# Second block: per-layer-embedding projection split around the feed-forward, its square sums moved to a fixed buffer, residual adds shared with GpSimd, shorter start-up

A Trainium2 kernel in raw Bass, reviewed for correctness before it was run.

## The reference

~~~python
import jax, jax.numpy as jnp
from jax import lax
import numpy as np
import math
D_MODEL = 1024
BATCH = 1
SEQ = 256
DEPTH = 1
CHUNK = 64
N_META = 16
Q_BLOCK = 128
HEAD_DIM = 64
N_HEADS_FOX = 8
N_HEADS_SB = 8
WIDTH_FOX = N_HEADS_FOX * HEAD_DIM
WIDTH_SB = N_HEADS_SB * HEAD_DIM
D_FF = 2816
CONV_WIDTH = 3
EPS = 1e-6
SPLIT_SIZES = (WIDTH_FOX, WIDTH_FOX, WIDTH_FOX, N_HEADS_FOX,
               WIDTH_SB, WIDTH_SB, WIDTH_SB, D_MODEL, D_MODEL)
PROJ_WIDTH = sum(SPLIT_SIZES)
SPLIT_POINTS = tuple(sum(SPLIT_SIZES[:i + 1]) for i in range(len(SPLIT_SIZES) - 1))
def rms_norm(x, g):
    xf = x.astype(jnp.float32)
    y = xf * lax.rsqrt(jnp.mean(xf * xf, axis=-1, keepdims=True) + EPS)
    return (y * g.astype(jnp.float32)).astype(x.dtype)
def _split_heads(t, n_heads):
    b, l, _ = t.shape
    return t.reshape(b, l, n_heads, HEAD_DIM).transpose(0, 2, 1, 3)
def _merge_heads(t):
    b, h, l, d = t.shape
    return t.transpose(0, 2, 1, 3).reshape(b, l, h * d)
def forgetting_attention(q, k, v, log_f):
    seq_len = q.shape[2]
    scale = HEAD_DIM ** -0.5
    c = jnp.cumsum(log_f, axis=-1)
    outs = []
    for start in range(0, seq_len, Q_BLOCK):
        end = min(start + Q_BLOCK, seq_len)
        s = jnp.einsum('bhqd,bhkd->bhqk', q[:, :, start:end], k[:, :, :end],
                       preferred_element_type=jnp.float32) * scale
        s = s + c[:, :, start:end, None] - c[:, :, None, :end]
        t_pos = jnp.arange(start, end)[:, None]
        s_pos = jnp.arange(end)[None, :]
        s = jnp.where(s_pos <= t_pos, s, -jnp.inf)
        p = jax.nn.softmax(s, axis=-1)
        outs.append(jnp.einsum('bhqk,bhkd->bhqd', p.astype(v.dtype), v[:, :, :end]))
    return jnp.concatenate(outs, axis=2)
def stick_breaking_attention(q, k, v):
    seq_len = q.shape[2]
    scale = HEAD_DIM ** -0.5
    outs = []
    for start in range(0, seq_len, Q_BLOCK):
        end = min(start + Q_BLOCK, seq_len)
        z = jnp.einsum('bhqd,bhkd->bhqk', q[:, :, start:end], k[:, :, :end],
                       preferred_element_type=jnp.float32) * scale
        t_pos = jnp.arange(start, end)[:, None]
        s_pos = jnp.arange(end)[None, :]
        causal = s_pos < t_pos
        log_keep = jnp.where(causal, jax.nn.log_sigmoid(-z), 0.0)
        later = lax.cumsum(log_keep, axis=3, reverse=True) - log_keep
        a = jnp.where(causal, jnp.exp(jax.nn.log_sigmoid(z) + later), 0.0)
        outs.append(jnp.einsum('bhqk,bhkd->bhqd', a.astype(v.dtype), v[:, :, :end]))
    return jnp.concatenate(outs, axis=2)
def causal_depthwise_conv(u, w, b):
    seq_len = u.shape[1]
    up = jnp.pad(u, ((0, 0), (CONV_WIDTH - 1, 0), (0, 0)))
    out = b.astype(u.dtype)
    for i in range(CONV_WIDTH):
        out = out + w[i] * up[:, i:i + seq_len]
    return out
def first_inputs(seed: int = 0) -> dict:
    key = jax.random.key(seed)
    ks = jax.random.split(key, 13)
    x = jax.random.normal(ks[0], (BATCH, SEQ, D_MODEL), jnp.float32)
    meta_tokens = jax.random.normal(ks[1], (N_META, D_MODEL), jnp.float32)
    norm_gains = 1.0 + 0.05 * jax.random.normal(ks[2], (DEPTH, 4, D_MODEL), jnp.float32)
    w_in = jax.random.normal(ks[3], (DEPTH, D_MODEL, PROJ_WIDTH), jnp.float32) * D_MODEL ** -0.5
    b_forget = jax.random.uniform(ks[4], (DEPTH, N_HEADS_FOX), jnp.float32, minval=1.0, maxval=6.0)
    w_o_fox = jax.random.normal(ks[5], (DEPTH, WIDTH_FOX, D_MODEL), jnp.float32) * WIDTH_FOX ** -0.5
    w_o_sb = jax.random.normal(ks[6], (DEPTH, WIDTH_SB, D_MODEL), jnp.float32) * WIDTH_SB ** -0.5
    w_out = jax.random.normal(ks[7], (DEPTH, D_MODEL, D_MODEL), jnp.float32) * D_MODEL ** -0.5
    w_up = jax.random.normal(ks[8], (DEPTH, D_MODEL, 2 * D_FF), jnp.float32) * D_MODEL ** -0.5
    conv_w = jax.random.normal(ks[9], (DEPTH, CONV_WIDTH, 2 * D_FF), jnp.float32) * CONV_WIDTH ** -0.5
    conv_b = 0.02 * jax.random.normal(ks[10], (DEPTH, 2 * D_FF), jnp.float32)
    w_down = jax.random.normal(ks[11], (DEPTH, D_FF, D_MODEL), jnp.float32) * D_FF ** -0.5
    return {"x": x, "meta_tokens": meta_tokens, "norm_gains": norm_gains, "w_in": w_in,
            "b_forget": b_forget, "w_o_fox": w_o_fox, "w_o_sb": w_o_sb, "w_out": w_out,
            "w_up": w_up, "conv_w": conv_w, "conv_b": conv_b, "w_down": w_down}
def first_block(x, meta_tokens, norm_gains, w_in, b_forget, w_o_fox, w_o_sb, w_out,
              w_up, conv_w, conv_b, w_down):
    batch = x.shape[0]
    meta = jnp.broadcast_to(meta_tokens[None].astype(x.dtype), (batch, N_META, D_MODEL))
    h = jnp.concatenate([meta, x], axis=1)
    for layer in range(DEPTH):
        xn = rms_norm(h, norm_gains[layer, 0])
        proj = xn @ w_in[layer]
        q_a, k_a, v_a, f_a, q_b, k_b, v_b, g_a, g_b = jnp.split(proj, SPLIT_POINTS, axis=-1)
        log_f = jax.nn.log_sigmoid((f_a + b_forget[layer]).astype(jnp.float32))
        o_a = forgetting_attention(_split_heads(q_a, N_HEADS_FOX), _split_heads(k_a, N_HEADS_FOX),
                                   _split_heads(v_a, N_HEADS_FOX), log_f.transpose(0, 2, 1))
        o_b = stick_breaking_attention(_split_heads(q_b, N_HEADS_SB), _split_heads(k_b, N_HEADS_SB),
                                       _split_heads(v_b, N_HEADS_SB))
        y_a = _merge_heads(o_a) @ w_o_fox[layer]
        y_b = _merge_heads(o_b) @ w_o_sb[layer]
        mixed = (jax.nn.sigmoid(g_a) * y_a + jax.nn.sigmoid(g_b) * y_b) @ w_out[layer]
        h = h + rms_norm(mixed, norm_gains[layer, 1])
        xn = rms_norm(h, norm_gains[layer, 2])
        u = causal_depthwise_conv(xn @ w_up[layer], conv_w[layer], conv_b[layer])
        u_gate, u_val = jnp.split(u, 2, axis=-1)
        ffn = (jax.nn.gelu(u_gate, approximate=True) * u_val) @ w_down[layer]
        h = h + rms_norm(ffn, norm_gains[layer, 3])
    return h[:, N_META:]
PLE_DIM = 256
N_DIFF_HEADS = 8
DIFF_HEAD_DIM = 64
DIFF_V_DIM = 2 * DIFF_HEAD_DIM
N_RET_HEADS = 4
RET_KEY_DIM = 128
RET_VAL_DIM = 2 * RET_KEY_DIM
D_FF_2 = 4 * D_MODEL
RET_CHUNK = 128
DIFF_QK_W = N_DIFF_HEADS * 2 * DIFF_HEAD_DIM
DIFF_V_W = N_DIFF_HEADS * DIFF_V_DIM
RET_QK_W = N_RET_HEADS * RET_KEY_DIM
RET_V_W = N_RET_HEADS * RET_VAL_DIM
IN_SPLITS = (DIFF_QK_W, DIFF_QK_W, DIFF_V_W,
             RET_QK_W, RET_QK_W, RET_V_W, RET_V_W,
             D_MODEL, D_MODEL)
D_IN = sum(IN_SPLITS)
def rms_norm_2(x, g):
    xf = x.astype(jnp.float32)
    y = xf * lax.rsqrt(jnp.mean(xf * xf, axis=-1, keepdims=True) + EPS)
    return (y * g.astype(jnp.float32)).astype(x.dtype)
def alibi_slopes(n_heads):
    return 2.0 ** (-8.0 * jnp.arange(1, n_heads + 1, dtype=jnp.float32) / n_heads)
def diff_attention(q, k, v, lam):
    B, S, H, _, d = q.shape
    e = v.shape[-1]
    n_blocks = S // Q_BLOCK
    scale = d ** -0.5
    kpos = jnp.arange(S)
    slopes = alibi_slopes(H)[:, None, None, None]
    def block(i):
        start = i * Q_BLOCK
        qb = lax.dynamic_slice_in_dim(q, start, Q_BLOCK, axis=1)
        s = jnp.einsum('bqhcd,bkhcd->bhcqk', qb, k).astype(jnp.float32) * scale
        qpos = start + jnp.arange(Q_BLOCK)
        dist = (qpos[:, None] - kpos[None, :]).astype(jnp.float32)
        logits = jnp.where(dist >= 0, s - slopes * dist, -jnp.inf)
        probs = jax.nn.softmax(logits, axis=-1)
        a = probs[:, :, 0] - lam * probs[:, :, 1]
        return jnp.einsum('bhqk,bkhe->bqhe', a.astype(v.dtype), v)
    out = lax.map(block, jnp.arange(n_blocks))
    return out.transpose(1, 0, 2, 3, 4).reshape(B, S, H, e)
def retention(q, k, v):
    B, S, H, dk = q.shape
    dv = v.shape[-1]
    C = RET_CHUNK
    n_chunks = S // C
    dt = q.dtype
    log_gamma = jnp.log(1.0 - 2.0 ** (-5.0 - jnp.arange(H, dtype=jnp.float32)))
    pos = jnp.arange(C, dtype=jnp.float32)
    rel = pos[:, None] - pos[None, :]
    decay_intra = jnp.where(rel >= 0, jnp.exp(log_gamma[:, None, None] * rel), 0.0).astype(dt)
    q_decay = jnp.exp(log_gamma[None, :] * (pos[:, None] + 1.0)).astype(dt)
    k_decay = jnp.exp(log_gamma[:, None] * (C - 1.0 - pos[None, :])).astype(dt)
    chunk_decay = jnp.exp(log_gamma * C).astype(dt)
    k = k * (dk ** -0.5)
    to_chunks = lambda t: t.reshape(B, n_chunks, C, H, t.shape[-1]).transpose(1, 0, 2, 3, 4)
    qc, kc, vc = to_chunks(q), to_chunks(k), to_chunks(v)
    def step(R, inp):
        qi, ki, vi = inp
        s = jnp.einsum('bnhk,bmhk->bhnm', qi, ki) * decay_intra
        intra = jnp.einsum('bhnm,bmhv->bnhv', s, vi)
        cross = jnp.einsum('bnhk,bhkv->bnhv', qi, R) * q_decay[None, :, :, None]
        R_new = R * chunk_decay[None, :, None, None] + jnp.einsum('bmhk,bmhv,hm->bhkv', ki, vi, k_decay)
        return R_new, intra + cross
    R0 = jnp.zeros((B, H, dk, dv), dt)
    _, out = lax.scan(step, R0, (qc, kc, vc))
    return out.transpose(1, 0, 2, 3, 4).reshape(B, S, H, dv)
def second_inputs(seed: int = 0) -> dict:
    key = jax.random.key(seed)
    ks = jax.random.split(key, 24)
    f32 = jnp.float32
    nrm = lambda k, shape, s: (jax.random.normal(k, shape, f32) * s)
    gain = lambda k, shape: 1.0 + 0.02 * jax.random.normal(k, shape, f32)
    L = DEPTH
    return {
        "x": nrm(ks[0], (BATCH, SEQ, D_MODEL), 1.0),
        "p": nrm(ks[1], (DEPTH, BATCH, SEQ, PLE_DIM), 1.0),
        "g_mix": gain(ks[2], (L, D_MODEL)),
        "w_in": nrm(ks[3], (L, D_MODEL, D_IN), D_MODEL ** -0.5),
        "lam_q1": nrm(ks[4], (L, DIFF_HEAD_DIM), 0.1),
        "lam_k1": nrm(ks[5], (L, DIFF_HEAD_DIM), 0.1),
        "lam_q2": nrm(ks[6], (L, DIFF_HEAD_DIM), 0.1),
        "lam_k2": nrm(ks[7], (L, DIFF_HEAD_DIM), 0.1),
        "g_diff_sub": gain(ks[8], (L, DIFF_V_DIM)),
        "g_ret_sub": gain(ks[9], (L, N_RET_HEADS, RET_VAL_DIM)),
        "w_branch_diff": nrm(ks[10], (L, DIFF_V_W, D_MODEL), DIFF_V_W ** -0.5),
        "w_branch_ret": nrm(ks[11], (L, RET_V_W, D_MODEL), RET_V_W ** -0.5),
        "w_out": nrm(ks[12], (L, D_MODEL, D_MODEL), D_MODEL ** -0.5),
        "g_mlp": gain(ks[13], (L, D_MODEL)),
        "w_ff1": nrm(ks[14], (L, D_MODEL, D_FF_2), D_MODEL ** -0.5),
        "w_ff2": nrm(ks[15], (L, D_FF_2, D_MODEL), D_FF_2 ** -0.5),
        "g_ple": gain(ks[16], (L, D_MODEL)),
        "w_ple_gate": nrm(ks[17], (L, D_MODEL, D_MODEL), D_MODEL ** -0.5),
        "w_ple": nrm(ks[18], (L, PLE_DIM, D_MODEL), PLE_DIM ** -0.5),
        "g_final": gain(ks[19], (D_MODEL,)),
    }
def second_block(x, p, g_mix, w_in, lam_q1, lam_k1, lam_q2, lam_k2, g_diff_sub, g_ret_sub,
              w_branch_diff, w_branch_ret, w_out, g_mlp, w_ff1, w_ff2, g_ple, w_ple_gate,
              w_ple, g_final):
    B, S, _ = x.shape
    split_idx = list(np.cumsum(IN_SPLITS)[:-1])
    for i in range(DEPTH):
        h = rms_norm_2(x, g_mix[i])
        proj = h @ w_in[i]
        qa, ka, va, qr, kr, vr, gr, gate_a, gate_r = jnp.split(proj, split_idx, axis=-1)
        lam_init = 0.8 - 0.6 * math.exp(-0.3 * i)
        lam = (jnp.exp(jnp.sum(lam_q1[i] * lam_k1[i]).astype(jnp.float32))
               - jnp.exp(jnp.sum(lam_q2[i] * lam_k2[i]).astype(jnp.float32)) + lam_init)
        qa = qa.reshape(B, S, N_DIFF_HEADS, 2, DIFF_HEAD_DIM)
        ka = ka.reshape(B, S, N_DIFF_HEADS, 2, DIFF_HEAD_DIM)
        va = va.reshape(B, S, N_DIFF_HEADS, DIFF_V_DIM)
        ya = diff_attention(qa, ka, va, lam)
        ya = (rms_norm_2(ya, g_diff_sub[i]) * (1.0 - lam_init)).reshape(B, S, DIFF_V_W)
        qr = qr.reshape(B, S, N_RET_HEADS, RET_KEY_DIM)
        kr = kr.reshape(B, S, N_RET_HEADS, RET_KEY_DIM)
        vr = vr.reshape(B, S, N_RET_HEADS, RET_VAL_DIM)
        yr = rms_norm_2(retention(qr, kr, vr), g_ret_sub[i]).reshape(B, S, RET_V_W)
        yr = jax.nn.silu(gr) * yr
        mixed = (jax.nn.sigmoid(gate_a) * (ya @ w_branch_diff[i])
                 + jax.nn.sigmoid(gate_r) * (yr @ w_branch_ret[i]))
        x = x + mixed @ w_out[i]
        h2 = rms_norm_2(x, g_mlp[i])
        x = x + jnp.square(jax.nn.relu(h2 @ w_ff1[i])) @ w_ff2[i]
        gate_p = jax.nn.sigmoid(rms_norm_2(x, g_ple[i]) @ w_ple_gate[i])
        x = x + gate_p * (p[i] @ w_ple[i])
    return rms_norm_2(x, g_final)
def setup_inputs(seed=0):
    out = dict(first_inputs(seed))
    for name, value in second_inputs(seed + 1).items():
        if name != "x":
            out[name + "_2"] = value
    return out
def reference(
    x, meta_tokens, norm_gains, w_in, b_forget, w_o_fox, w_o_sb, w_out, w_up, conv_w, conv_b,
    w_down, p_2, g_mix_2, w_in_2, lam_q1_2, lam_k1_2, lam_q2_2, lam_k2_2, g_diff_sub_2,
    g_ret_sub_2, w_branch_diff_2, w_branch_ret_2, w_out_2, g_mlp_2, w_ff1_2, w_ff2_2, g_ple_2,
    w_ple_gate_2, w_ple_2, g_final_2,
):
    x = first_block(
        x, meta_tokens, norm_gains, w_in, b_forget, w_o_fox, w_o_sb, w_out, w_up, conv_w,
        conv_b, w_down,
    )
    return second_block(
        x, p_2, g_mix_2, w_in_2, lam_q1_2, lam_k1_2, lam_q2_2, lam_k2_2, g_diff_sub_2,
        g_ret_sub_2, w_branch_diff_2, w_branch_ret_2, w_out_2, g_mlp_2, w_ff1_2, w_ff2_2,
        g_ple_2, w_ple_gate_2, w_ple_2, g_final_2,
    )
_drawn_inputs = setup_inputs
def setup_inputs(seed=0):
    import zlib
    import numpy as np
    out = dict(_drawn_inputs(seed))
    spreads = {}
    factors = {'conv_b': 3.039,
     'g_mix_2': 5.298,
     'lam_q1_2': 200.0,
     'lam_k1_2': 5.993,
     'lam_q2_2': 40.84,
     'lam_k2_2': 23.877,
     'g_diff_sub_2': 190.3,
     'g_ret_sub_2': 37.996,
     'g_mlp_2': 13.837,
     'g_ple_2': 200.0,
     'w_ple_gate_2': 31.568,
     'p_2': 8.0,
     'w_ple_2': 8.0}
    for name, (base, spread) in spreads.items():
        noise = np.random.default_rng([zlib.crc32(name.encode()), seed]).standard_normal(out[name].shape)
        drawn = base * np.exp(spread * noise) if base else spread * noise
        out[name] = __import__('jax').numpy.asarray(drawn.astype(out[name].dtype))
    for name, factor in factors.items():
        out[name] = (out[name] * factor).astype(out[name].dtype)
    return out
~~~

## The kernel before

This version passed the check below.

Parts that the change does not touch are left out, as marked.

~~~python
from contextlib import ExitStack
import numpy as np
import concourse.bass as bass
from concourse import mybir
P = 128
F32 = mybir.dt.float32
F32R = mybir.dt.float32r
ALU = mybir.AluOpType
ACT = mybir.ActivationFunctionType
AX = mybir.AxisListType
EXP_SET = "natural_log_exp_and_others"
SIG_SET = "sigmoid_and_others"
GELU_SET = "gelu_apprx_tanh_and_others"
NM = 16
L = 272
T0 = 14
LQ = L - T0
S = 256
KT = 8
FF1 = 22
FF2 = 32
EPS = 1e-6
NEG = -3.0e38
BIG = 2.0 ** 108
LAG1, LAG2 = 1, 2
WARM = 10
N_BLOCKS = (8 + 4) + (8 + 4) + 1 + 16 + 8 + 8 + 3 * FF1 + (16 + 8) + (8 + 8) + 8 + 16 + 16 + 8 + 2 * FF2 + 2 + 8
class Queue:
    def __init__(self, engine, sem):
        self.e, self.sem, self.n, self.seen = engine, sem, 0, {}
    def wait(self, *tokens):
        for sem, value in tokens:
            if self.seen.get(sem.name, 0) < value:
                self.seen[sem.name] = value
                self.e.wait_ge(sem, value)
    def do(self, fn, *tokens, signal=True):
        self.wait(*tokens)
        if not signal:
            fn(self.e)
            return None
        self.n += 1
        fn(self.e).then_inc(self.sem, 1)
        return (self.sem, self.n)
    def raw(self, fn):
        fn(self.e)
class Slots:
    def __init__(self, bufs):
        self.bufs, self.at, self.readers = list(bufs), 0, {}
    def take(self):
        i = self.at % len(self.bufs)
        self.at += 1
        return self.bufs[i], self.readers.get(i, ()), i
    def give(self, i, *tokens):
        self.readers[i] = tokens
def program(nc, wts, xT, cst, fcst, lamv, pT, out):
    ctx = ExitStack()
    with ctx:
        def sb(name, shape, dt=F32):
            return ctx.enter_context(nc.sbuf_tensor(name, shape, dt))
        def sem(name):
            return ctx.enter_context(nc.semaphore(name))
        NRAW, NHL = 4, 4
        raw = sb("raw", [P, NRAW, 1024])
        wh = sb("wh", [P, NHL, 1024], F32R)
        wl = sb("wl", [P, NHL, 1024], F32R)
        hT = sb("hT", [P, KT, L])
        xnh = sb("xnh", [P, KT, L], F32R)
        xnl = sb("xnl", [P, KT, L], F32R)
        a1h = sb("a1h", [P, KT, LQ], F32R)
        a1l = sb("a1l", [P, KT, LQ], F32R)
        a2h = sb("a2h", [P, KT, S], F32R)
        a2l = sb("a2l", [P, KT, S], F32R)
        qk = sb("qk", [P, 16, L])
        va = sb("va", [P, 12, 512])
        gt = sb("gt", [P, 16, LQ])
        gr = sb("gr", [P, KT, S])
        work = sb("work", [P, 8, 416])
        tmpb = sb("tmpb", [P, 6, L])
# ... lines 79 to 88 left out
        bank = [ctx.enter_context(nc.psum_tensor(f"bank{i}", [P, 512], F32)) for i in range(8)]
        s_raw = [sem(f"s_raw{i}") for i in range(NRAW)]
        s_in = [sem(f"s_in{i}") for i in range(6)]
        s_out = sem("s_out")
        pe, act, dve = Queue(nc.tensor, sem("s_pe")), Queue(nc.scalar, sem("s_act")), Queue(nc.vector, sem("s_dve"))
        pool, sp = Queue(nc.gpsimd, sem("s_pool")), Queue(nc.sync, sem("s_sp"))
        ident = csb[:, C_IDENT:C_IDENT + 128]
        ones = onesb[:, :]
        negu = csb[:, C_NEGU:C_NEGU + 128]
        negone = csb[:, C_NEG1:C_NEG1 + 128]
# ... lines 99 to 101 left out
        mmask = csb[:, C_MMASK:C_MMASK + 128]
        def load_in(i, dst, src):
            sp.raw(lambda e: e.dma_start(dst, src).then_inc(s_in[i], 16))
            return (s_in[i], 16)
        stream = {"loaded": 0, "split": 0, "token": {}, "read": {}, "freed": {}}
        def load_block(i):
            s = i % NRAW
            if i >= NRAW:
                sp.wait(*stream["read"][i - NRAW])
            sp.raw(lambda e: e.dma_start(raw[:, s, :], wts[i]).then_inc(s_raw[s], 16))
            stream["loaded"] = i + 1
        def split_block(i):
            while stream["loaded"] <= i:
                load_block(stream["loaded"])
# ... lines 116 to 136 left out
        cursor = {"block": 0}
        def next_block():
            i = cursor["block"]
            cursor["block"] += 1
            return (*block(i), i)
        def mm(o, lhsT, rhs, start, stop, *tokens, signal=False):
            return pe.do(lambda e: e.matmul(o, lhsT, rhs, start=start, stop=stop, skip_group_check=True),
                         *tokens, signal=signal)
        background, held = [], set()
        IN_FLIGHT = 4
# ... lines 147 to 162 left out
        def use_all_banks(tokens_by_bank):
# ... lines 164 to 166 left out
            return order
        def project(xh, xl, ks, o, wh_, wl_, xtok, wtok, kx=None, start=True, stop=True, extra=()):
            for n, k in enumerate(ks):
                x = kx[n] if kx else n
# ... lines 171 to 177 left out
            return t
        def split_act(src, hi, lo, tok, free=()):
            th = act.do(lambda e: e.activation(hi, src, ACT.Copy), tok, *free)
            tl = dve.do(lambda e: e.tensor_tensor(lo, src, hi.bitcast(F32), ALU.subtract), tok, th, *free)
# ... lines 182 to 184 left out
        t_x = [load_in(0, hT[:, 0:4, :], xT[0:4].rearrange("k p t -> p k t")),
               load_in(5, hT[:, 4:8, :], xT[4:8].rearrange("k p t -> p k t"))]
        t_x = [t_x[k // 4] for k in range(KT)]
        t_col = load_in(2, ccol[:, :], fcst)
        for i in range(NRAW):
            load_block(i)
        t_cst = load_in(1, csb[:, :], cst)
        t_lam = load_in(3, lamb[:, :, :], lamv)
        eps = ccol[:, COL_EPS:COL_EPS + 1]
        sq = Slots(range(2))
        tmp = Slots(range(6))
        rbuf = Slots(range(2))
        def square_sum(src, tok, b, n, first, last, btok=()):
            _, free, i = sq.take()
            t = act.do(lambda e: e.activation(sqb[:, i, 0:n], src, ACT.Square), *tok, *free)
            tm = mm(b, ones, sqb[:, i, 0:n], first, last, t, t_ones, *btok, signal=True)
            sq.give(i, tm)
            return tm
        def rsqrt(b, n, width, tok, set_name=None):
            _, free, i = rbuf.take()
            if set_name:
                act.raw(lambda e: e.preload_act_table_set(EXP_SET))
# ... lines 207 to 210 left out
        def normalise(src, r, tr, gcol, n, hi, lo, toks, free=()):
            done, before = [], None
            for k in range(KT + 1):
                now = None
                if k < KT:
                    _, tfree, i = tmp.take()
                    t = dve.do(lambda e, k=k, i=i: e.scalar_tensor_tensor(
                        tmpb[:, i, 0:n], src(k), ccol[:, gcol + k:gcol + k + 1], r, ALU.mult, ALU.mult),
                        tr, t_col, toks[k], *tfree)
                    th = act.do(lambda e, k=k, i=i: e.activation(hi(k), tmpb[:, i, 0:n], ACT.Copy), t, *free)
                    now = (k, i, t, th)
                if before:
# ... lines 223 to 225 left out
                    tmp.give(i, tl)
                    done.append(tl)
                before = now
            return done
        def norm_all(src, gcol, n, hi, lo, toks, free, load_set=True, b=None, summed=None):
            if summed is None:
                b_, bfree, bi = main.take()
                b = bank[b_][:, 0:n]
                for k in range(KT):
                    tm = square_sum(src(k), [toks[k]], b, n, k == 0, k == KT - 1, bfree if k == 0 else ())
                r, tl1, tr, ri = rsqrt(b, n, 1024, tm, load_set)
                main.give(bi, tl1)
            else:
                r, tl1, tr, ri = rsqrt(b, n, 1024, summed, load_set)
            done = normalise(src, r, tr, gcol, n, hi, lo, toks, free)
            rbuf.give(ri, (dve.sem, dve.n))
            return done, tl1
        XH = lambda n0, n1: (lambda k: xnh[:, k, n0:n1])
        XL = lambda n0, n1: (lambda k: xnl[:, k, n0:n1])
        hk = lambda k: hT[:, k, :]
        for i in range(WARM):
            mm(bank[1][:, 0:128], ones, ones, True, True, t_ones)
        b_, _, bi_ = main.take()
        for k in range(KT):
            x2 = qk[:, k, :]
            if k % 2:
                t = dve.do(lambda e, k=k, x2=x2: e.tensor_tensor(x2, hk(k), hk(k), ALU.mult), t_x[k])
            else:
                t = act.do(lambda e, k=k, x2=x2: e.activation(x2, hk(k), ACT.Square), t_x[k])
            tm = mm(bank[b_][:, 0:L], ones, x2, k == 0, k == KT - 1, t, signal=True)
        split_block(0)
        split_block(1)
        xn_tok, tl1 = norm_all(hk, COL_G0, L, XH(0, L), XL(0, L), t_x, (), load_set=None, b=bank[b_][:, 0:L], summed=tm)
        main.give(bi_, tl1)
        ready = []
        def group(g, n0, n1, ring):
            i0 = cursor["block"]
            wt = block(i0)[2]
            cursor["block"] += g
            got = [ring.take() for _ in range(g)]
            xh, xl = XH(n0, n1), XL(n0, n1)
            for k in range(KT):
                for j in range(g):
                    s_ = (i0 + j) % NHL
                    h, l = wh[:, s_, k * 128:(k + 1) * 128], wl[:, s_, k * 128:(k + 1) * 128]
                    o = bank[got[j][0]][:, 0:n1 - n0]
                    mm(o, h, xh(k), k == 0, False, stream["token"][i0 + j], xn_tok[k], *(got[j][1] if k == 0 else ()))
                    mm(o, h, xl(k), False, False)
                    t = mm(o, l, xh(k), False, k == KT - 1, signal=k == KT - 1)
                    if k == KT - 1:
                        stream["freed"][i0 + j] = t
                        ready.append((o, t, got[j][2]))
        def tile(n0, n1, ring, skip=None):
            if ready:
                return ready.pop(0)
            h, l, wt, i = next_block()
            b, bfree, bi = ring.take()
            if bi == skip:
                b, bfree, bi = ring.take()
            o = bank[b][:, 0:n1 - n0]
            t = project(XH(n0, n1), XL(n0, n1), range(KT), o, h, l, xn_tok, wt, extra=bfree)
            stream["freed"][i] = t
            return o, t, bi
        def out_tile(n0, n1, evac):
            o, t, bi = tile(n0, n1, main)
            toks = evac(o, t)
            main.give(bi, *toks)
            pump()
            return toks[-1]
        def copy_to(dst, scale=None, eng="act"):
            def evac(o, t):
                if eng == "act":
                    if scale is None:
                        return [act.do(lambda e: e.activation(dst, o, ACT.Copy), t)]
                    return [act.do(lambda e: e.activation(dst, o, ACT.Copy, scale=scale), t)]
                if scale is None:
                    return [dve.do(lambda e: e.tensor_copy(dst, o), t)]
                return [dve.do(lambda e: e.tensor_scalar(dst, o, scale, None, ALU.mult), t)]
            return evac
        def values(chunks, pieces, dst):
            got = [main.take() for _ in chunks]
            for q in range(4):
                h, l, wt, i = next_block()
                for kk in range(2):
                    k = 2 * q + kk
                    mh, ml = h[:, kk * 512:kk * 512 + 512], l[:, kk * 512:kk * 512 + 512]
                    for c, (c0, rows) in enumerate(chunks):
                        o = bank[got[c][0]][:, 0:512]
                        sh, sl = xnh[:, k, c0:c0 + 128], xnl[:, k, c0:c0 + 128]
                        mm(o, sh, mh, k == 0, False, wt, xn_tok[k], *(got[c][1] if k == 0 else ()))
                        mm(o, sh, ml, False, False)
                        t = mm(o, sl, mh, False, k == KT - 1, signal=True)
                    pump()
                stream["freed"][i] = t
            toks = []
            for c, (c0, rows) in enumerate(chunks):
                t1 = dve.do(lambda e, c=c, rows=rows: e.tensor_copy(dst(c)[0:rows, :], bank[got[c][0]][0:rows, 0:512]), t)
                main.give(got[c][2], t1)
                toks.append(t1)
            return toks
        CH1 = [(0, NM), (NM, 128), (NM + 128, 128)]
# ... lines 327 to 329 left out
        B_S, B_T, B_O = (3, 4), (5, 6), 7
# ... lines 331 to 529 left out
        g_tok = [out_tile(T0, L, copy_to(gt[:, m, :], None, "act" if m % 2 else "dve")) for m in range(16)]
        xn_read = (pe.sem, pe.n)
        drain_background()
        act.raw(lambda e: e.preload_act_table_set(SIG_SET))
# ... lines 534 to 539 left out
        gate_tok = gates(LQ)
        main = use_all_banks({0: main.readers.get(0, ()), 1: main.readers.get(1, ()), 2: main.readers.get(2, ()),
                              3: free_s[0], 4: free_s[1], 5: free_t[0], 6: free_t[1], 7: free_o["t"]})
        def mix(m, n, oa, ob, ta, tb):
            _, f1, i1 = tmp.take()
            _, f2, i2 = tmp.take()
            x1, x2 = tmpb[:, i1, 0:n], tmpb[:, i2, 0:n]
            t1 = dve.do(lambda e: e.tensor_tensor(x1, oa, gt[:, m, 0:n], ALU.mult), ta, gate_tok[m], *f1)
            t2 = dve.do(lambda e: e.tensor_tensor(x2, ob, gt[:, 8 + m, 0:n], ALU.mult), tb, *f2)
            t3 = pool.do(lambda e: e.tensor_tensor(x1, x1, x2, ALU.add), t1, t2)
            def split():
                th, tl = split_act(x1, xnh[:, m, 0:n], xnl[:, m, 0:n], t3, (xn_read,))
                tmp.give(i1, tl)
                tmp.give(i2, t3)
                mix_tok.append(tl)
            late.append(split)
            return t1, t2
        late = []
# ... lines 558 to 560 left out
        mix_tok = []
        A1H, A1L = (lambda k: a1h[:, k, :]), (lambda k: a1l[:, k, :])
        for m in range(8):
            h, l, wt, i = next_block()
            ba, fa, ia = main.take()
            bb, fb, ib = main.take()
            oa, ob = bank[ba][:, 0:LQ], bank[bb][:, 0:LQ]
            tb = project(A1H, A1L, range(4, 8), ob, h, l, o_tok, wt, kx=[4, 5, 6, 7], extra=fb)
            ta = project(A1H, A1L, range(0, 4), oa, h, l, o_tok, wt, kx=[0, 1, 2, 3], extra=fa)
            stream["freed"][i] = ta
            do_late()
            t1, t2 = mix(m, LQ, oa, ob, ta, tb)
            main.give(ia, t1)
            main.give(ib, t2)
        do_late()
        xn_tok = mix_tok
        act.raw(lambda e: e.preload_act_table_set(EXP_SET))
        bs, fs, is_ = main.take()
        ssb = bank[bs]
        mt_tok = []
        group(3, 0, LQ, main)
        for m in range(8):
            o, t, bi = tile(0, LQ, main, is_)
            tc = dve.do(lambda e, o=o, m=m: e.tensor_copy(qk[:, m, 0:LQ], o), t)
            if m:
                tm = square_sum(qk[:, m - 1, 0:LQ], [mt_tok[m - 1]], ssb[:, 0:LQ], LQ, m == 1, False, fs)
            mt_tok.append(tc)
            main.give(bi, tc)
        xn_read = t
        tm = square_sum(qk[:, 7, 0:LQ], [mt_tok[7]], ssb[:, 0:LQ], LQ, False, True)
        r, tl1, tr, ri = rsqrt(ssb[:, 0:LQ], LQ, 1024, tm)
        main.give(is_, tl1)
        def add_normed(src, r, tr, gcol, toks, n0, n1):
            b_, bfree, bi = main.take()
            b = bank[b_][:, 0:n1 - n0]
            done = []
            for k in range(KT):
                _, tfree, i = tmp.take()
                x = tmpb[:, i, 0:n1 - n0]
                t = dve.do(lambda e, k=k, x=x: e.scalar_tensor_tensor(
                    x, src(k), ccol[:, gcol + k:gcol + k + 1], r, ALU.mult, ALU.mult), tr, toks[k], *tfree)
                t = dve.do(lambda e, k=k, x=x: e.tensor_tensor(
                    hT[:, k, n0:n1], hT[:, k, n0:n1], x, ALU.add), t)
                tmp.give(i, t)
                done.append(t)
                tm = square_sum(hT[:, k, n0:n1], [t], b, n1 - n0, k == 0, k == KT - 1, bfree if k == 0 else ())
            return done, b, tm, bi
        h_tok, b, tm, bi = add_normed(lambda k: qk[:, k, 0:LQ], r, tr, COL_G1, mt_tok, T0, L)
        rbuf.give(ri, h_tok[-1])
        xn_tok, tl1 = norm_all(lambda k: hT[:, k, T0:L], COL_G2, LQ, XH(0, LQ), XL(0, LQ), h_tok, (xn_read,),
                               load_set=None, b=b, summed=tm)
        main.give(bi, tl1)
        act.raw(lambda e: e.preload_act_table_set(GELU_SET))
        readers = {i: main.readers.get(i, ()) for i in range(8)}
        def ffn(n_tiles, lag, up, get_z):
            for step in range(n_tiles + lag):
                if step < n_tiles:
                    up(step)
                j = step - lag + 1
                if j <= 0:
                    continue
                zh, zl, tz, give = get_z(j - 1)
                h, l, wt, i = next_block()
                for m in range(8):
                    o = bank[4 + m // 2][:, (m % 2) * S:(m % 2) * S + S]
                    extra = readers[4 + m // 2] if j == 1 and m % 2 == 0 else ()
                    a, c = h[:, m * 128:(m + 1) * 128], l[:, m * 128:(m + 1) * 128]
                    mm(o, a, zh, j == 1 and m % 2 == 0, False, wt, tz, *extra)
                    mm(o, a, zl, False, False)
                    t = mm(o, c, zh, False, j == n_tiles, signal=(m == 7 or j == n_tiles))
                    if j == n_tiles:
                        down_tok.append(t)
                stream["freed"][i] = t
                give(t)
        upb = Slots(range(4))
        for i in range(4):
            upb.give(i, *readers[i])
        zs = Slots(range(4))
        zinfo = {}
        def up_tile(n0, n1):
            return tile(n0, n1, upb)
        def conv_up(j):
            pieces = []
            for half in range(2):
                o, t, bi = up_tile(0, LQ)
                c = COL_CONV + 4 * (half * FF1 + j)
                _, f, i = tmp.take()
                x = tmpb[:, i, 0:S]
                t1 = act.do(lambda e, o=o, x=x, c=c: e.activation(x, o[:, 2:2 + S], ACT.Identity,
                                                                  bias=ccol[:, c + 3:c + 4], scale=ccol[:, c + 2:c + 3]), t, *f)
                for s in (1, 0):
                    t1 = dve.do(lambda e, o=o, x=x, c=c, s=s: e.scalar_tensor_tensor(
                        x, o[:, s:s + S], ccol[:, c + s:c + s + 1], x, ALU.mult, ALU.add), t1)
                upb.give(bi, t1)
                pieces.append((x, t1, i))
            (g, tg, ig), (v, tv, iv) = pieces
            t2 = act.do(lambda e: e.activation(g, g, ACT.Gelu_apprx_tanh), tg)
            t3 = dve.do(lambda e: e.tensor_tensor(v, g, v, ALU.mult), t2, tv)
            _, zf, zi = zs.take()
            zh, zl = a2h[:, zi, :], a2l[:, zi, :]
            th, tl = split_act(v, zh, zl, t3, zf)
            tmp.give(ig, t3)
            tmp.give(iv, tl)
            zinfo[j] = (zh, zl, tl, lambda t, zi=zi: zs.give(zi, t))
        down_tok = []
        group(3, 0, LQ, upb)
        ffn(FF1, LAG1, conv_up, lambda j: zinfo[j])
        xn_read = (pe.sem, pe.n)
        act.raw(lambda e: e.preload_act_table_set(EXP_SET))
        FD = lambda m: bank[4 + m // 2][:, (m % 2) * S:(m % 2) * S + S]
        main = Slots(range(4))
        for i in range(4):
            main.give(i, *upb.readers.get(i, ()))
# ... lines 674 to 707 left out
        CK = ((0, 128), (128, 384))
# ... lines 709 to 802 left out
        def ret_head(h):
# ... lines 804 to 818 left out
            for j in range(2):
                v = lambda c, j=j: va[:, 4 + 2 * (h // 2) + c, (h % 2) * 256 + j * 128:(h % 2) * 256 + (j + 1) * 128]
                mm(o[:, j * S:j * S + S], v(0), p[:, 0:256], j == 0, False, t1, *vr_tok, *free_o[par])
                t2 = mm(o[:, j * S + 128:j * S + S], v(1), p[:, 256:384], False, j == 1, signal=True)
            wfree[4 * par] = (t2,)
            yr = qk[:, 2 * h:2 * h + 2, 0:S]
            t3 = dve.do(lambda e: e.tensor_copy(yr, o[:, 0:512].rearrange("p (j n) -> p j n", j=2)), t2, ya_tok[2 * h + 1])
            free_o[par] = (t3,)
            held.difference_update([("w", par), ("o", par)])
            ts = [act.do(lambda e, j=j: e.activation(qk[:, 8 + 2 * h + j, 0:S], qk[:, 2 * h + j, 0:S], ACT.Square), t3)
                  for j in range(2)]
            yield from pause(2)
            yield from hold("t")
            ssb = bank[B_T2][:, 0:S]
            for j in range(2):
                tm = mm(ssb, ones, qk[:, 8 + 2 * h + j, 0:S], j == 0, j == 1, ts[j], *free_t[0], signal=True)
            r, t4, tr, ri = rsqrt(ssb, S, 256, tm)
            free_t[0] = (t4,)
            for j in range(2):
                g = COL_GRET + 2 * h + j
                t5 = dve.do(lambda e, j=j, g=g: e.scalar_tensor_tensor(
                    qk[:, 2 * h + j, 0:S], qk[:, 2 * h + j, 0:S], ccol[:, g:g + 1], r, ALU.mult, ALU.mult), tr)
                yr_tok[2 * h + j] = t5
            rbuf.give(ri, t5)
            held.remove("t")
        def silu(m):
            _, f, i = tmp.take()
            x = tmpb[:, i, 0:S]
            t1 = act.do(lambda e: e.activation(x, gr[:, m, :], ACT.Sigmoid), gr_tok[m], *f)
            t2 = dve.do(lambda e: e.tensor_tensor(gr[:, m, :], gr[:, m, :], qk[:, m, 0:S], ALU.mult), t1, yr_tok[m])
            t3 = dve.do(lambda e: e.tensor_tensor(x, x, gr[:, m, :], ALU.mult), t1, t2)
            yield
            th, tl = split_act(x, a2h[:, m, :], a2l[:, m, :], t3)
            tmp.give(i, tl)
            yr_tok[m] = tl
        background += [ret_head(h) for h in range(4)]
        gr_tok = [out_tile(0, S, copy_to(gr[:, m, :], None, "act" if m % 2 else "dve")) for m in range(8)]
        drain_background()
        act.raw(lambda e: e.preload_act_table_set(SIG_SET))
        background += [silu(m) for m in range(8)]
        def sigmoid_to(dst):
            return lambda o, t: [act.do(lambda e: e.activation(dst, o, ACT.Sigmoid), t)]
        g_tok = [out_tile(0, S, sigmoid_to(gt[:, m, 0:S])) for m in range(16)]
        gate_tok = {m: g_tok[8 + m] for m in range(8)}
        xn_read = (pe.sem, pe.n)
        drain_background()
        main = use_all_banks({0: main.readers.get(0, ()), 1: main.readers.get(1, ()), 2: main.readers.get(2, ()),
                              3: free_s[0], 4: free_s[1], 5: free_t[0], 6: free_o[0], 7: free_o[1]})
        mix_tok = []
        A1 = (lambda k: a1h[:, k, 0:S]), (lambda k: a1l[:, k, 0:S])
        A2 = (lambda k: a2h[:, k, :]), (lambda k: a2l[:, k, :])
        for m in range(8):
            res = []
            for (ah, al), tk in ((A1, ya_tok), (A2, yr_tok)):
                h, l, wt, i = next_block()
                b, bfree, bi = main.take()
                o = bank[b][:, 0:S]
                t = project(ah, al, range(KT), o, h, l, tk, wt, extra=bfree)
                stream["freed"][i] = t
                res.append((o, t, bi))
            (oa, ta, ia), (ob, tb, ib) = res
            do_late()
            t1, t2 = mix(m, S, oa, ob, ta, tb)
            main.give(ia, t1)
            main.give(ib, t2)
        do_late()
        xn_tok = mix_tok
        act.raw(lambda e: e.preload_act_table_set(EXP_SET))
        bs, fs, is_ = main.take()
        ssb = bank[bs][:, 0:S]
        new_tok = []
        group(3, 0, S, main)
        for m in range(8):
            o, t, bi = tile(0, S, main, is_)
            tc = dve.do(lambda e, o=o, m=m: e.tensor_tensor(xk(m), xk(m), o, ALU.add), t)
            if m:
                square_sum(xk(m - 1), [new_tok[m - 1]], ssb, S, m == 1, False, fs)
            new_tok.append(tc)
            main.give(bi, tc)
        xn_read = t
        tm = square_sum(xk(7), [new_tok[7]], ssb, S, False, True)
        xn_tok, tl1 = norm_all(xk, COL_GMLP, S, XH(0, S), XL(0, S), new_tok, (xn_read,), load_set=None, b=ssb, summed=tm)
        main.give(is_, tl1)
        readers = {i: main.readers.get(i, ()) for i in range(8)}
        upb = Slots(range(4))
        for i in range(4):
            upb.give(i, *readers[i])
        zs = Slots(range(4))
        for i in range(4):
            zs.give(i, (pe.sem, pe.n))
        def relu_up(j):
            o, t, bi = up_tile(0, S)
            _, f, i = tmp.take()
            x = tmpb[:, i, 0:S]
            t1 = act.do(lambda e: e.activation(x, o, ACT.Relu), t, *f)
            upb.give(bi, t1)
            t2 = dve.do(lambda e: e.tensor_tensor(x, x, x, ALU.mult), t1)
            _, zf, zi = zs.take()
            zh, zl = a2h[:, zi, :], a2l[:, zi, :]
            th, tl = split_act(x, zh, zl, t2, zf)
            tmp.give(i, tl)
            zinfo[j] = (zh, zl, tl, lambda t, zi=zi: zs.give(zi, t))
        down_tok = []
        group(3, 0, S, upb)
        ffn(FF2, LAG2, relu_up, lambda j: zinfo[j])
        xn_read = (pe.sem, pe.n)
        pp = lambda k: qk[:, 8 + k, 0:S]
        p_f = lambda k: qk[:, k, 0:S]
        t_p = (s_in[4], 16)
        sp.wait(yr_tok[7])
        load_in(4, qk[:, 0:2, 0:S], pT.rearrange("k p t -> p k t"))
        pt = []
        for k in range(2):
            pt.append(split_act(p_f(k), a1h[:, k, 0:S], a1l[:, k, 0:S], t_p, (xn_read,))[1])
        ple_up = Slots(range(4))
        for i in range(4):
            ple_up.give(i, *upb.readers.get(i, ()))
        pp_tok = []
        new_tok = []
        for m in range(8):
            new_tok.append(dve.do(lambda e, m=m: e.tensor_tensor(xk(m), xk(m), FD(m), ALU.add), down_tok[7]))
        bsum = bank[4][:, 0:S]
        for m in range(8):
            if m % 4 == 0:
                h, l, wt, i = next_block()
            b, bfree, bi = ple_up.take()
            o = bank[b][:, 0:S]
            t = project(A1[0], A1[1], [2 * (m % 4), 2 * (m % 4) + 1], o, h, l, pt, wt, kx=[0, 1], extra=bfree)
            if m % 4 == 3:
                stream["freed"][i] = t
            tc = act.do(lambda e, o=o, m=m: e.activation(pp(m), o, ACT.Copy), t)
            ple_up.give(bi, tc)
            pp_tok.append(tc)
            tm = square_sum(xk(m), [new_tok[m]], bsum, S, m == 0, m == KT - 1, (new_tok[7],) if m == 0 else ())
        xn_tok, tl1 = norm_all(xk, COL_GPLE, S, XH(0, S), XL(0, S), new_tok, (xn_read,), load_set=None, b=bsum, summed=tm)
        act.raw(lambda e: e.preload_act_table_set(SIG_SET))
        main = Slots([0, 1, 2, 3, 5, 6, 7])
        for i in range(4):
            main.give(i, *ple_up.readers.get(i, ()))
        for i in (4, 5, 6):
            main.give(i, new_tok[7])
        bsum = bank[4][:, 0:S]
        fin_tok = []
        group(3, 0, S, main)
        for m in range(8):
            o, t, bi = tile(0, S, main)
            _, f, ti = tmp.take()
            x = tmpb[:, ti, 0:S]
            t1 = act.do(lambda e, o=o, x=x: e.activation(x, o, ACT.Sigmoid), t, *f)
            main.give(bi, t1)
            t2 = dve.do(lambda e, x=x, m=m: e.tensor_tensor(x, x, pp(m), ALU.mult), t1, pp_tok[m])
            t3 = dve.do(lambda e, x=x, m=m: e.tensor_tensor(xk(m), xk(m), x, ALU.add), t2)
            tmp.give(ti, t3)
            if m:
                square_sum(xk(m - 1), [fin_tok[m - 1]], bsum, S, m == 1, False, (tl1,))
            fin_tok.append(t3)
        tm = square_sum(xk(7), [fin_tok[7]], bsum, S, False, True)
        r, t4, tr, ri = rsqrt(bsum, S, 1024, tm, True)
        for k in range(KT):
            g = COL_GFIN + k
            t = dve.do(lambda e, k=k, g=g: e.scalar_tensor_tensor(
                xk(k), xk(k), ccol[:, g:g + 1], r, ALU.mult, ALU.mult), tr)
            if k % 2 == 1:
                sp.wait(t)
                sp.raw(lambda e, k=k: e.dma_start(out[k - 1:k + 1].rearrange("k p t -> p k t"),
                                                  hT[:, k - 1:k + 1, NM:L]).then_inc(s_out, 16))
        sp.wait((s_out, 64))
        assert cursor["block"] == N_BLOCKS and stream["loaded"] == N_BLOCKS, (cursor, stream["loaded"], N_BLOCKS)
C_IDENT, C_NEGU, C_NEG1 = 0, 128, 256
C_FMASK = 384
C_DIST = C_FMASK + 416
C_DECAY = C_DIST + 384
C_MMASK = C_DECAY + 4 * 384
C_SEL = C_MMASK + 128
NCST = C_SEL + 8
COL_G0, COL_G1, COL_G2, COL_G3, COL_GMIX, COL_GMLP, COL_GPLE, COL_GFIN = (8 * i for i in range(8))
COL_BF, COL_GDIFF, COL_GRET, COL_EPS = 64, 65, 66, 74
COL_CONV = 75
NCOL = COL_CONV + 4 * 2 * FF1 + 1
def constants():
# ... lines 999 to 1014 left out
    c[0:2, C_MMASK:C_MMASK + 128] = np.tile(np.where(np.arange(NM)[None, :] <= T0 + np.arange(2)[:, None], 0.0, NEG), (1, 8))
    c[0:8, C_SEL:C_SEL + 8] = np.eye(8)
    return c
def kernel(**inputs):
    import concourse.bacc as _bacc
    from concourse.bass_utils import run_bass_kernel_spmd as _run
    a = {k: np.asarray(v) for k, v in inputs.items()}
    def stationary(w):
        k, m = w.shape
        return w.reshape(k // P, P, m // P, P).transpose(2, 1, 0, 3).reshape(m // P, P, k)
    def moving(w):
        return w.reshape(4, 2, P, 512).transpose(0, 2, 1, 3).reshape(4, P, 1024)
    def both(w0, w1):
        return np.stack([stationary(w0), stationary(w1)], 1).reshape(-1, P, 1024)
    w_in = a["w_in"][0]
    at = np.cumsum([0, 512, 512, 512, 8, 512, 512, 512, 1024, 1024])
    qa, ka, v_a, fa, qb, kb, v_b, ga, gb = (w_in[:, s:e] for s, e in zip(at[:-1], at[1:]))
    f_pad = np.concatenate([fa, np.zeros((1024, 120), np.float32)], 1)
    up = stationary(a["w_up"][0])
    down = a["w_down"][0].reshape(FF1, P, 1024)
    ff = []
    for j in range(FF1 + LAG1):
        if j < FF1:
            ff += [up[j], up[FF1 + j]]
        if j >= LAG1:
            ff.append(down[j - LAG1])
    w2 = a["w_in_2"][0]
    at = np.cumsum([0, 1024, 1024, 1024, 512, 512, 1024, 1024, 1024, 1024])
    q2, k2, v2, qr, kr, vr, g_r, g_a2, g_r2 = (w2[:, s:e] for s, e in zip(at[:-1], at[1:]))
    bd, br = stationary(a["w_branch_diff_2"][0]), stationary(a["w_branch_ret_2"][0])
    f1, f2 = stationary(a["w_ff1_2"][0]), a["w_ff2_2"][0].reshape(FF2, P, 1024)
    ff2 = []
    for j in range(FF2 + LAG2):
        if j < FF2:
            ff2.append(f1[j])
        if j >= LAG2:
            ff2.append(f2[j - LAG2])
    wp = a["w_ple_2"][0].reshape(2, P, 2, 4, P).transpose(2, 1, 3, 0, 4).reshape(2, P, 1024)
    wo = np.concatenate([a["w_o_fox"][0], a["w_o_sb"][0]], 0)
    wts = np.concatenate([
        moving(v_b), moving(v_a), stationary(f_pad), both(qb, kb), both(qa, ka),
        stationary(ga), stationary(gb), stationary(wo), stationary(a["w_out"][0]), np.stack(ff),
        moving(v2[:, 0:512]), moving(v2[:, 512:]), both(q2, k2), stationary(qr), stationary(kr),
        moving(vr[:, 0:512]), moving(vr[:, 512:]), stationary(g_r), stationary(g_a2), stationary(g_r2),
        np.stack([x for m in range(8) for x in (bd[m], br[m])]), stationary(a["w_out_2"][0]), np.stack(ff2),
        wp, stationary(a["w_ple_gate_2"][0])], 0)
    assert wts.shape[0] == N_BLOCKS, wts.shape
    tokens = np.concatenate([a["meta_tokens"], a["x"][0]], 0)
    xT = np.ascontiguousarray(tokens.T).reshape(KT, P, L)
    col = lambda g: g.reshape(-1, P).T
    b8 = np.zeros((P, 1), np.float32)
    b8[0:8, 0] = a["b_forget"][0]
    conv = np.concatenate([a["conv_w"][0], a["conv_b"]], 0).reshape(4, 2 * FF1, P).transpose(2, 1, 0).reshape(P, -1)
    ng = a["norm_gains"][0]
    fcst = np.concatenate([
        col(ng[0]), col(ng[1]), col(ng[2]), col(ng[3]), col(a["g_mix_2"][0]), col(a["g_mlp_2"][0]), col(a["g_ple_2"][0]),
        col(a["g_final_2"]), b8, col(a["g_diff_sub_2"][0]), col(a["g_ret_sub_2"][0]), np.full((P, 1), EPS, np.float32),
        conv, np.zeros((P, 1), np.float32)], 1)
    assert fcst.shape[1] == NCOL
    lam = np.stack([a[n][0] for n in ("lam_q1_2", "lam_k1_2", "lam_q2_2", "lam_k2_2")])
    arrays = {
        "wts": wts, "xT": xT, "cst": constants(), "fcst": np.ascontiguousarray(fcst),
        "lamv": np.ascontiguousarray(np.broadcast_to(lam[None], (P, 4, 64))),
        "pT": np.ascontiguousarray(a["p_2"][0, 0].T).reshape(2, P, S),
    }
    nc = _bacc.Bacc("TRN2", target_bir_lowering=False, num_devices=1)
    args = [nc.dram_tensor(f"in_{n}", v.shape, F32, kind="ExternalInput").ap() for n, v in arrays.items()]
    args.append(nc.dram_tensor("out_0", (KT, P, S), F32, kind="ExternalOutput").ap())
    program(nc, *args)
    r = _run(nc, [{f"in_{n}": v for n, v in arrays.items()}], core_ids=[0])
    got = r.results[0]["out_0"]
    return np.ascontiguousarray(got.reshape(1024, S).T)[None]
~~~

## The change

The change takes work off the serial stretches around the second feed-forward. `pT` is loaded and split right after the branch mix, and half of the `w_ple_2` projection is issued between the square sum and the rest of the RMS norm before the feed-forward; the other half stays after the feed-forward, with the weight blocks reordered to match. After the feed-forward, the residual adds start bank by bank, and the squares go straight into the free `qk` rows so that the PE sums them in one run. Smaller items send every second residual add in `add_normed` to GpSimd, cut two warm-up matmuls and drop one early weight split.

~~~diff
--- before.py
+++ after.py
@@ -22,9 +22,9 @@
 EPS = 1e-6
 NEG = -3.0e38
 BIG = 2.0 ** 108
 LAG1, LAG2 = 1, 2
-WARM = 10
+WARM = 8
 N_BLOCKS = (8 + 4) + (8 + 4) + 1 + 16 + 8 + 8 + 3 * FF1 + (16 + 8) + (8 + 8) + 8 + 16 + 16 + 8 + 2 * FF2 + 2 + 8
 class Queue:
     def __init__(self, engine, sem):
         self.e, self.sem, self.n, self.seen = engine, sem, 0, {}
@@ -253,9 +253,8 @@
             else:
                 t = act.do(lambda e, k=k, x2=x2: e.activation(x2, hk(k), ACT.Square), t_x[k])
             tm = mm(bank[b_][:, 0:L], ones, x2, k == 0, k == KT - 1, t, signal=True)
         split_block(0)
-        split_block(1)
         xn_tok, tl1 = norm_all(hk, COL_G0, L, XH(0, L), XL(0, L), t_x, (), load_set=None, b=bank[b_][:, 0:L], summed=tm)
         main.give(bi_, tl1)
         ready = []
         def group(g, n0, n1, ring):
@@ -598,9 +597,9 @@
                 _, tfree, i = tmp.take()
                 x = tmpb[:, i, 0:n1 - n0]
                 t = dve.do(lambda e, k=k, x=x: e.scalar_tensor_tensor(
                     x, src(k), ccol[:, gcol + k:gcol + k + 1], r, ALU.mult, ALU.mult), tr, toks[k], *tfree)
-                t = dve.do(lambda e, k=k, x=x: e.tensor_tensor(
+                t = (pool if k % 2 == 0 else dve).do(lambda e, k=k, x=x: e.tensor_tensor(
                     hT[:, k, n0:n1], hT[:, k, n0:n1], x, ALU.add), t)
                 tmp.give(i, t)
                 done.append(t)
                 tm = square_sum(hT[:, k, n0:n1], [t], b, n1 - n0, k == 0, k == KT - 1, bfree if k == 0 else ())
@@ -882,13 +881,31 @@
             main.give(ia, t1)
             main.give(ib, t2)
         do_late()
         xn_tok = mix_tok
+        mixed = (pe.sem, pe.n)
         act.raw(lambda e: e.preload_act_table_set(EXP_SET))
         bs, fs, is_ = main.take()
         ssb = bank[bs][:, 0:S]
+        pp = lambda k: qk[:, 8 + k, 0:S]
+        sp.wait(yr_tok[7])
+        t_p = load_in(4, qk[:, 0:2, 0:S], pT.rearrange("k p t -> p k t"))
+        pp_tok = []
+        def ple(tiles, ring):
+            for m in tiles:
+                if m % 4 == 0:
+                    h, l, wt, i = next_block()
+                b, bfree, bi = ring.take()
+                o = bank[b][:, 0:S]
+                t = project(A1[0], A1[1], [2 * (m % 4), 2 * (m % 4) + 1], o, h, l, pt, wt, kx=[0, 1], extra=bfree)
+                if m % 4 == 3:
+                    stream["freed"][i] = t
+                tc = act.do(lambda e, o=o, m=m: e.activation(pp(m), o, ACT.Copy), t)
+                ring.give(bi, tc)
+                pp_tok.append(tc)
         new_tok = []
         group(3, 0, S, main)
+        pt = [split_act(qk[:, k, 0:S], a1h[:, k, 0:S], a1l[:, k, 0:S], t_p, (mixed,))[1] for k in range(2)]
         for m in range(8):
             o, t, bi = tile(0, S, main, is_)
             tc = dve.do(lambda e, o=o, m=m: e.tensor_tensor(xk(m), xk(m), o, ALU.add), t)
             if m:
@@ -896,8 +913,14 @@
             new_tok.append(tc)
             main.give(bi, tc)
         xn_read = t
         tm = square_sum(xk(7), [new_tok[7]], ssb, S, False, True)
+        spare = Slots([i for i in range(8) if i != bs])
+        for i in range(7):
+            spare.give(i, *main.readers.get(spare.bufs[i], ()))
+        ple(range(4), spare)
+        for i in range(4):
+            main.give(spare.bufs[i], pp_tok[i])
         xn_tok, tl1 = norm_all(xk, COL_GMLP, S, XH(0, S), XL(0, S), new_tok, (xn_read,), load_set=None, b=ssb, summed=tm)
         main.give(is_, tl1)
         readers = {i: main.readers.get(i, ()) for i in range(8)}
         upb = Slots(range(4))
@@ -921,44 +944,25 @@
         down_tok = []
         group(3, 0, S, upb)
         ffn(FF2, LAG2, relu_up, lambda j: zinfo[j])
         xn_read = (pe.sem, pe.n)
-        pp = lambda k: qk[:, 8 + k, 0:S]
-        p_f = lambda k: qk[:, k, 0:S]
-        t_p = (s_in[4], 16)
-        sp.wait(yr_tok[7])
-        load_in(4, qk[:, 0:2, 0:S], pT.rearrange("k p t -> p k t"))
-        pt = []
-        for k in range(2):
-            pt.append(split_act(p_f(k), a1h[:, k, 0:S], a1l[:, k, 0:S], t_p, (xn_read,))[1])
         ple_up = Slots(range(4))
         for i in range(4):
             ple_up.give(i, *upb.readers.get(i, ()))
-        pp_tok = []
-        new_tok = []
-        for m in range(8):
-            new_tok.append(dve.do(lambda e, m=m: e.tensor_tensor(xk(m), xk(m), FD(m), ALU.add), down_tok[7]))
+        new_tok = [dve.do(lambda e, m=m: e.tensor_tensor(xk(m), xk(m), FD(m), ALU.add), down_tok[m - m % 2 + 1])
+                   for m in range(8)]
+        x2 = [act.do(lambda e, m=m: e.activation(qk[:, m, 0:S], xk(m), ACT.Square), new_tok[m], pt[1]) for m in range(8)]
+        ple(range(4, 8), ple_up)
         bsum = bank[4][:, 0:S]
         for m in range(8):
-            if m % 4 == 0:
-                h, l, wt, i = next_block()
-            b, bfree, bi = ple_up.take()
-            o = bank[b][:, 0:S]
-            t = project(A1[0], A1[1], [2 * (m % 4), 2 * (m % 4) + 1], o, h, l, pt, wt, kx=[0, 1], extra=bfree)
-            if m % 4 == 3:
-                stream["freed"][i] = t
-            tc = act.do(lambda e, o=o, m=m: e.activation(pp(m), o, ACT.Copy), t)
-            ple_up.give(bi, tc)
-            pp_tok.append(tc)
-            tm = square_sum(xk(m), [new_tok[m]], bsum, S, m == 0, m == KT - 1, (new_tok[7],) if m == 0 else ())
+            tm = mm(bsum, ones, qk[:, m, 0:S], m == 0, m == KT - 1, x2[m], signal=m == KT - 1)
         xn_tok, tl1 = norm_all(xk, COL_GPLE, S, XH(0, S), XL(0, S), new_tok, (xn_read,), load_set=None, b=bsum, summed=tm)
         act.raw(lambda e: e.preload_act_table_set(SIG_SET))
         main = Slots([0, 1, 2, 3, 5, 6, 7])
         for i in range(4):
             main.give(i, *ple_up.readers.get(i, ()))
         for i in (4, 5, 6):
             main.give(i, new_tok[7])
-        bsum = bank[4][:, 0:S]
         fin_tok = []
         group(3, 0, S, main)
         for m in range(8):
             o, t, bi = tile(0, S, main)
@@ -1055,10 +1059,10 @@
         moving(v_b), moving(v_a), stationary(f_pad), both(qb, kb), both(qa, ka),
         stationary(ga), stationary(gb), stationary(wo), stationary(a["w_out"][0]), np.stack(ff),
         moving(v2[:, 0:512]), moving(v2[:, 512:]), both(q2, k2), stationary(qr), stationary(kr),
         moving(vr[:, 0:512]), moving(vr[:, 512:]), stationary(g_r), stationary(g_a2), stationary(g_r2),
-        np.stack([x for m in range(8) for x in (bd[m], br[m])]), stationary(a["w_out_2"][0]), np.stack(ff2),
-        wp, stationary(a["w_ple_gate_2"][0])], 0)
+        np.stack([x for m in range(8) for x in (bd[m], br[m])]), stationary(a["w_out_2"][0]), wp[0:1], np.stack(ff2),
+        wp[1:2], stationary(a["w_ple_gate_2"][0])], 0)
     assert wts.shape[0] == N_BLOCKS, wts.shape
     tokens = np.concatenate([a["meta_tokens"], a["x"][0]], 0)
     xT = np.ascontiguousarray(tokens.T).reshape(KT, P, L)
     col = lambda g: g.reshape(-1, P).T
~~~

## The check

The check is the build for the chip, then a run in the instruction-level simulator with its race detector on. The run must end, and the outputs must be finite and agree with the reference within bounds. The ways it can end:

A. it passes
B. a data race: two accesses to the same memory (SBUF, PSUM or DRAM) that nothing orders, a PSUM bank conflict among them
C. a semaphore race: a wait that different increments can meet, or an increment or clear that is not ordered with a wait and can change what the wait sees
D. deadlock or hang: instructions wait on each other for ever, whether the build finds the cycle, the simulator stops, or the run times out
E. NaN or inf turns up in an output or on the way
F. wrong values: finite, but they differ from the reference by more than the check allows
G. a read of memory that was never written or still holds another tile's data, or an access out of bounds
H. the build refuses the kernel: no space, an operand or instruction that the hardware rules do not allow, or a check of the builder such as low-precision accumulation
I. the chip stops the program with an error

## The review, before the run

**Weight stream.** The host order is now `w_out_2`, `wp[0:1]`, `ff2`, `wp[1:2]`, gate. The kernel takes 3+5 `w_out` blocks, one in `ple(range(4))`, the feed-forward, then one in `ple(range(4, 8))`. The total is unchanged, and `stream["freed"][i]` is set at m=3 and m=7, before the next block is requested. Dropping `split_block(1)` only delays that split. Safe.

**p load.** `sp.wait(yr_tok[7])` follows the silu reads of `qk[:, 0:2]`. `s_in[4]` gets one increment of 16 and one target value. The a1 overwrite waits for `mixed`, the last branch matmul. Nothing rewrites `a1h[:, 0:2]` or `a1l[:, 0:2]` before the second `ple`. The squares that reuse `qk[:, 0:2]` wait for `pt[1]`. Safe.

**Early ple banks.** The branch loop takes 16 slots, so `bs` is 0. `group` takes 1, 2, 3; m=3..6 take 4..7; m=7 skips 0 and takes 1. `spare` is banks 1..7 with the matching readers, and `ple(range(4))` uses 1..4. `main.give(spare.bufs[i], pp_tok[i])` passes those readers on to `upb` and to `readers[4]`. Safe if slot index equals bank, as the existing `readers` code also assumes.

**pp rows.** `qk[:, 8:16]` was last read by retention matmuls, and each ACT copy waits for a later PE token. `pp_tok` stays in order 0..7. Safe.

**GpSimd adds.** The pool add waits for the DVE product and touches only SBUF. Its token goes to `tmp.give`, `done` and `square_sum`. `h_tok[-1]` is k=7, still DVE, so `rbuf` is covered. Safe.

**Residual adds after the feed-forward.** `down_tok[m - m % 2 + 1]` waits for both halves of each bank, so DVE does not read a half while the PE writes the other. Safe.

**Square sum into bank 4: least trust.** `FD(0)` is bank 4 columns 0:256 and `FD(1)` is bank 4 columns 256:512. DVE reads them in `new_tok[0]` and `new_tok[1]`. The old first matmul into `bsum = bank[4][:, 0:S]` carried `(new_tok[7],) if m == 0`. The new one is `mm(bsum, ones, qk[:, m, 0:S], m == 0, m == KT - 1, x2[m], ...)`.

At m=0 it waits for `x2[0]`, which waits for `new_tok[0]` and the old `pt[1]`. Neither implies `new_tok[1]`. The PE work in between is `ple(range(4, 8))`. It waits for old `pt` tokens, ReLU readers of banks 0..3, and the `wp[1]` split. `group` needs block lookahead of at least two, so that split was issued during the feed-forward, before any `new_tok`. The four projections use four distinct banks, so they do not wait for their own ACT copies.

The PE start matmul into bank 4 is therefore unordered against the DVE read of `FD(1)`. The columns differ, but the Trainium skill's "PSUM — Partial Sum Buffer" page says that two engines on one bank and quadrant collide even at disjoint columns. At m=1 `x2[1]` closes the gap, one matmul too late.

In likely timing the 24 or so ple matmuls hide the overlap. A detector that follows tokens at bank granularity would still report it; one that compares bytes or actual times would not.

**Deadlock.** Every wait names a token issued earlier in the program. The ACT wait for `mixed` and `t_p` comes after the splits that `group` needs. None found.

**Numerics and tables.** Same squares, same sum order, same splits. Square and Copy run in the set already in use at these points.

A 37%, B 54%, C 1%, D 2%, E 1%, F 2%, G 1%, H 1%, I 1%.

Forecast: B.

## The result

The version failed with a data race.

~~~text
PsumBankConflict: PSUM bank conflict (core 0): PE WRITE(bank4) and the earlier DVE READ(bank4) both use PSUM bank 4, partitions 0-31, and nothing orders them: the earlier instruction is DVE instruction #1055 and engine PE is only synchronized with DVE instructions through #1054. Two engines may not access one 2048-byte PSUM bank within the same 32-partition quadrant at the same time, reads included and whether or not their bytes overlap (here partitions 0-127 on DVE and 0-127 on PE): the bank is one single-ported RAM per partition and the hardware does not arbitrate. On trn2 the NEFF runs to completion and NRT reports TRAINIUM_NC_ERROR_TYPE_PSUM_COLLISION (NRT_EXEC_COMPLETED_WITH_ERR, code 1004), a colliding read can return corrupted data and a colliding Activation or DVE write is mostly dropped; measured for every pairing of a PE write, an Activation read or write and a DVE read or write in one block, clean across quadrants and across banks. Order the two with a semaphore wait, or put them on different banks. (neuron-cc's scheduler fences such pairs, in a pass concourse does not run; Tile serializes the accesses to each PSUM bank.)
Prior Instruction I-12606 : DVE TensorTensor out=[dt.float32@hT_set+288:[[2176, 128], [1, 256]]] in=[dt.float32@hT_set+288:[[2176, 128], [1, 256]], dt.float32@bank4_set+256:[[512, 128], [1, 256]]] op=AluOpType.add  update:S[s_dve]++1
Current Instruction I-12677 :  PE Matmult wait:S[s_act]>=791 out=[dt.float32@bank4_set:[[512, 128], [1, 256]]] in=[dt.float32@qk_set:[[4352, 128], [1, 256]], dt.float32@onesb_set:[[128, 128], [1, 128]]] start_tensor_calc=True stop_tensor_calc=False tile_size=(128, 128) tile_position=(0, 0) 
~~~

## The repair

A later version passed the same check. Against the failing version:

~~~diff
--- before.py
+++ after.py
@@ -948,19 +948,19 @@
         ple_up = Slots(range(4))
         for i in range(4):
             ple_up.give(i, *upb.readers.get(i, ()))
         new_tok = [dve.do(lambda e, m=m: e.tensor_tensor(xk(m), xk(m), FD(m), ALU.add), down_tok[m - m % 2 + 1])
                    for m in range(8)]
         x2 = [act.do(lambda e, m=m: e.activation(qk[:, m, 0:S], xk(m), ACT.Square), new_tok[m], pt[1]) for m in range(8)]
         ple(range(4, 8), ple_up)
         bsum = bank[4][:, 0:S]
         for m in range(8):
-            tm = mm(bsum, ones, qk[:, m, 0:S], m == 0, m == KT - 1, x2[m], signal=m == KT - 1)
+            tm = mm(bsum, ones, qk[:, m, 0:S], m == 0, m == KT - 1, x2[m], new_tok[1], signal=m == KT - 1)
         xn_tok, tl1 = norm_all(xk, COL_GPLE, S, XH(0, S), XL(0, S), new_tok, (xn_read,), load_set=None, b=bsum, summed=tm)
         act.raw(lambda e: e.preload_act_table_set(SIG_SET))
         main = Slots([0, 1, 2, 3, 5, 6, 7])
         for i in range(4):
             main.give(i, *ple_up.readers.get(i, ()))
         for i in (4, 5, 6):
             main.give(i, new_tok[7])
         fin_tok = []
         group(3, 0, S, main)
~~~

## Why

The fault is the token list of one matmul. After the second feed-forward, `FD(0)` lies in bank 4, columns 0:256, and `FD(1)` in bank 4, columns 256:512. DVE reads them in `new_tok[0]` and `new_tok[1]`. The new code then uses columns 0:256 of the same bank as an accumulator, `bsum = bank[4][:, 0:S]`, and its matmul at m=0 waits for `x2[0]` alone.

`x2[0]` is an ACT square that waits for `new_tok[0]` and `pt[1]`. `pt[1]` is a DVE token from long before. So through `x2[0]` the PE knows of DVE work up to `new_tok[0]` and no further. The next DVE instruction, `new_tok[1]`, is still unordered, and it reads bank 4.

The tool's numbers fit this exactly:

- The prior instruction writes `hT_set+288`. A row of `hT` is 272 long and the data starts at `NM` = 16, so 272 + 16 = 288 is `xk(1)`.
- It reads `bank4_set+256`, which is `FD(1)`. This is `new_tok[1]`, DVE instruction #1055.
- "only synchronized with DVE instructions through #1054" is `new_tok[0]`, issued just before it.
- The current instruction has `start_tensor_calc=True` and reads `qk_set` with no offset, which is the m=0 matmul. Its wait, `S[s_act]>=791`, is the token `x2[0]`.

The bytes do not overlap. The conflict is over the bank and the quadrant.

The version before had the edge: its `square_sum` into `bsum` carried `(new_tok[7],) if m == 0`. Replacing `square_sum` with a bare `mm` dropped that argument. Between the two, `ple(range(4, 8), ple_up)` adds no edge either: it uses banks 0 to 3, and the message shows that none of its waits carries the PE past #1054.

The repair adds `new_tok[1]` to the same `mm` call. Of these residual adds, only `new_tok[0]` and `new_tok[1]` read bank 4, and DVE token values rise in order, so waiting for the second covers both. `Queue.wait` skips values already seen, so the added argument costs one wait at m=0 and nothing at m=1 to 7. This is a real semaphore wait, so it cures the fault and does not merely silence the check. Carrying `new_tok[7]` at m=0, as the old code did, would order the pair too, at the cost of a longer wait (not run).

The repair diff touches nothing else, and the repaired version passed. The GpSimd adds, the earlier `pT` load, the split projection, the reordered weight blocks, `WARM = 8`, the dropped `split_block(1)` and the finer `down_tok[m - m % 2 + 1]` therefore needed no change. The last of these orders PE writes before DVE reads, which is the other direction. The split did help to expose the gap: with all eight projection tiles at this place, tiles 4 to 7 would reuse banks 0 to 3 and wait for ACT copies issued after the squares, and that would carry the PE past `new_tok[1]` (by the code, not run).

The evidence does not settle whether the two accesses would meet in time. The report is about missing order, not about an observed overlap.

## On a chip

The hazard is real on a chip, by the Trainium skill's "PSUM — Partial Sum Buffer" page: a PE write and a VectorE read in one bank and quadrant at the same time raise `PSUM_COLLISION`, disjoint columns included, and the colliding read can return wrong data, here part of the residual add into `xk(1)`. Whether it would strike in this kernel is not run: by the code the PE still has the last down-projection matmuls for m=2 to 7 and all of `ple(range(4, 8))` to issue after `down_tok[1]`, which probably lets DVE finish first, but nothing guarantees it.

## The review in hindsight

The review was right and named the exact pair. The deciding step was to ask what the m=0 token implies: "it waits for `x2[0]`, which waits for `new_tok[0]` and the old `pt[1]`. Neither implies `new_tok[1]`." It also found the dropped `(new_tok[7],) if m == 0` by comparing the old first matmul with the new one, and it checked that the projection in between supplies no hidden edge.

One flaw is in the weighing. It left 37% on a pass because "one that compares bytes or actual times would not" report the overlap. Letter B of the check names "a PSUM bank conflict among them", so a detector that works by bank was the expected one, and an open edge that had been traced deserved more than 54%.

## What to carry to other kernels

When a helper that carries a "bank is free" token is replaced by a direct matmul, list every token the old first write waited for and find, for each one, what gives that order in the new call. For a PSUM accumulator placed in a bank that held other results, check that the first write is ordered after every reader, on each engine, of the whole bank in the quadrants it writes, not only after the reader of the columns it overwrites. A wait on a producer chain orders what the tokens in that chain cover; by itself it does not order the next instruction on the same engine.
